# A change to a kernel

A Trainium2 kernel in Tile. Each change is traced through the code before it is run; then its result is given, and at the end why.

## The inputs

From the reference program:

~~~python
D_MODEL = 1024
BATCH = 1
SEQ = 256
DEPTH = 1
CHUNK = 64
N_META = 16
Q_BLOCK = 128
HEAD_DIM = 64
N_HEADS_FOX = 8
N_HEADS_SB = 8
WIDTH_FOX = N_HEADS_FOX * HEAD_DIM
WIDTH_SB = N_HEADS_SB * HEAD_DIM
D_FF = 2816
CONV_WIDTH = 3
EPS = 1e-6
SPLIT_SIZES = (WIDTH_FOX, WIDTH_FOX, WIDTH_FOX, N_HEADS_FOX,
               WIDTH_SB, WIDTH_SB, WIDTH_SB, D_MODEL, D_MODEL)
PROJ_WIDTH = sum(SPLIT_SIZES)
SPLIT_POINTS = tuple(sum(SPLIT_SIZES[:i + 1]) for i in range(len(SPLIT_SIZES) - 1))
PLE_DIM = 256
N_DIFF_HEADS = 8
DIFF_HEAD_DIM = 64
DIFF_V_DIM = 2 * DIFF_HEAD_DIM
N_RET_HEADS = 4
RET_KEY_DIM = 128
RET_VAL_DIM = 2 * RET_KEY_DIM
D_FF_2 = 4 * D_MODEL
RET_CHUNK = 128
DIFF_QK_W = N_DIFF_HEADS * 2 * DIFF_HEAD_DIM
DIFF_V_W = N_DIFF_HEADS * DIFF_V_DIM
RET_QK_W = N_RET_HEADS * RET_KEY_DIM
RET_V_W = N_RET_HEADS * RET_VAL_DIM
D_IN = sum(IN_SPLITS)
_drawn_inputs = setup_inputs
def setup_inputs(seed=0):
    out = dict(first_inputs(seed))
    for name, value in second_inputs(seed + 1).items():
        if name != "x":
            out[name + "_2"] = value
    return out
def setup_inputs(seed=0):
    import zlib
    import numpy as np
    out = dict(_drawn_inputs(seed))
    spreads = {}
    factors = {'conv_b': 3.039,
     'g_mix_2': 5.298,
     'lam_q1_2': 200.0,
     'lam_k1_2': 5.993,
     'lam_q2_2': 40.84,
     'lam_k2_2': 23.877,
     'g_diff_sub_2': 190.3,
     'g_ret_sub_2': 37.996,
     'g_mlp_2': 13.837,
     'g_ple_2': 200.0,
     'w_ple_gate_2': 31.568,
     'p_2': 8.0,
     'w_ple_2': 8.0}
    for name, (base, spread) in spreads.items():
        noise = np.random.default_rng([zlib.crc32(name.encode()), seed]).standard_normal(out[name].shape)
        drawn = base * np.exp(spread * noise) if base else spread * noise
        out[name] = __import__('jax').numpy.asarray(drawn.astype(out[name].dtype))
    for name, factor in factors.items():
        out[name] = (out[name] * factor).astype(out[name].dtype)
    return out
~~~

## The kernel

This version passes the check below. Parts that the changes do not touch are left out, as marked.

~~~python
from contextlib import ExitStack
import numpy as np
import concourse.bass as bass
import concourse.bass_isa as bass_isa
import concourse.tile as tile
from concourse import mybir
from concourse._compat import with_exitstack
F32 = mybir.dt.float32
F32R = mybir.dt.float32r
BF16 = mybir.dt.bfloat16
AF = mybir.ActivationFunctionType
ALU = mybir.AluOpType
AX = mybir.AxisListType
PSUM = bass.MemoryType.PSUM
P = 128
D = 1024
KD = D // P
L1 = 272
T0 = 14
NQ = L1 - T0
N2 = 256
FF1 = 2816
KF1 = FF1 // P
FF2 = 4096
KF2 = FF2 // P
EPS = 1e-6
NEG = -1.0e30
BIG = 2.0 ** 120
LAM_INIT = 0.2
SLAB = 8 * 264
SIGMOID = "sigmoid_and_others"
EXP_LN = "natural_log_exp_and_others"
AHEAD = 2
RAW = 5
WARM = 10
TOK1 = ((0, 128), (128, 128), (256, 16))
TOKQ = ((0, 86), (86, 86), (172, 86))
TOK2 = ((0, 128), (128, 128))
def f32(ap):
    return ap.bitcast(F32)
class Weights:
    def __init__(self, nc, raw, hi, lo, plan):
        self.nc, self.rawp, self.hip, self.lop = nc, raw, hi, lo
        self.plan = plan
        self.raw, self.parts = {}, {}
        self.loaded = 0
        self.units = 0
        self.todo = []
        self.at = 0
        self.share = self.lows = 0
    def load(self, upto):
        while self.loaded < min(upto, 2 * len(self.plan)):
            i, half = divmod(self.loaded, 2)
            src, nk, ncol = self.plan[i]
            k0, k1 = (nk // 2, nk) if half else (0, nk // 2)
            t = self.rawp.tile([P, SLAB // 2], F32, tag="raw", name="raw")
            v = t[:, :(k1 - k0) * ncol].rearrange("p (k c) -> p k c", k=k1 - k0)
            self.nc.sync.dma_start(v, src[k0 * P:k1 * P, :].rearrange("(k p) c -> p k c", p=P))
            self.raw[self.loaded] = t
            self.loaded += 1
    def split_unit(self):
        i, half = divmod(self.units, 2)
        if i >= len(self.plan):
            return
        _, nk, ncol = self.plan[i]
        if half == 0:
            self.parts[i] = (self.hip.tile([P, SLAB], F32R, tag="whi", name="whi"),
                             self.lop.tile([P, SLAB], F32R, tag="wlo", name="wlo"))
        hi, lo = self.parts[i]
        k0 = (nk // 2) * half
        k1 = nk if half else nk // 2
        a, b = k0 * ncol, k1 * ncol
        w = self.raw.pop(self.units)[:, :b - a]
        self.nc.scalar.activation(hi[:, a:b], w, AF.Copy)
        self.todo.append((lo[:, a:b], w, hi[:, a:b]))
        self.units += 1
    def finish(self, idle=False):
        for lo, w, hi in self.todo:
            self.lows += 1
            idle = idle or self.share and self.lows % self.share == 0
            eng = self.nc.gpsimd if idle else self.nc.vector
            eng.tensor_tensor(lo, w, f32(hi), ALU.subtract)
        self.todo = []
        self.load(self.units + RAW)
    def start(self, n=None):
        lead = self.units - 2 * self.at
        for _ in range(min(2 * AHEAD - lead, n or (2 if lead < 2 else 1))):
            self.split_unit()
    def pump(self, n=None):
        self.start(n)
        self.finish()
    def next(self):
        i = self.at
        while self.units < 2 * (i + 1):
            self.split_unit()
            self.finish()
        self.at = i + 1
        _, nk, ncol = self.plan[i]
        hi, lo = self.parts.pop(i)
        return (hi[:, :nk * ncol].rearrange("p (k c) -> p k c", k=nk),
                lo[:, :nk * ncol].rearrange("p (k c) -> p k c", k=nk))
class Side:
    def __init__(self):
        self.evacs, self.first = [], []
        self.active, self.queue = [], []
        self.clock = 0
        self.due = 0
    def add(self, gen, gap=2.0):
        self.queue.append((gen, gap))
    @staticmethod
    def step(gens):
        keep = []
        for g in gens:
            try:
                next(g)
                keep.append(g)
            except StopIteration:
                pass
        return keep
    def evac(self):
        self.first = self.step(self.first)
        keep = []
        for stage, g in sorted(self.evacs, key=lambda e: e[0]):
            if self.step([g]):
                keep.append((stage + 1, g))
        self.evacs = keep
    def tick(self):
        self.clock += 1
        self.active = self.step(self.active)
        if self.queue and self.clock >= self.due:
            g, gap = self.queue.pop(0)
            self.due = max(self.due + gap, self.clock + gap - 0.75)
            self.active += self.step([g])
    def flush(self):
        while self.evacs:
            self.evac()
    def drain(self):
        while self.queue or self.active:
            self.tick()
# ... lines 140 to 144 left out
):
    nc = tc.nc
    ctx.enter_context(tc.manual_schedule())
    cp = ctx.enter_context(tc.tile_pool(name="const", bufs=1))
    up = ctx.enter_context(tc.tile_pool(name="act", bufs=1))
    rawp = ctx.enter_context(tc.tile_pool(name="rawp", bufs=RAW))
    hip = ctx.enter_context(tc.tile_pool(name="hip", bufs=3))
    lop = ctx.enter_context(tc.tile_pool(name="lop", bufs=3))
    tp = ctx.enter_context(tc.tile_pool(name="tmp", bufs=2))
    sp = ctx.enter_context(tc.tile_pool(name="small", bufs=2))
    mmp = ctx.enter_context(tc.tile_pool(name="mm", bufs=4, space=PSUM))
    atp = ctx.enter_context(tc.tile_pool(name="at", bufs=4, space=PSUM))
    V, A, T, G = nc.vector, nc.scalar, nc.tensor, nc.gpsimd
    w_in, w_in_2 = w_in[0], w_in_2[0]
    plan = []
    def cols(w, c0, n, k0=0, nk=KD):
        plan.append((w[k0 * P:(k0 + nk) * P, c0:c0 + n], nk, n))
    def all_cols(w, c0, width, step=256, nk=KD):
        for c in range(c0, c0 + width, step):
            cols(w, c, step, 0, nk)
    cols(w_in, 1024, 256)
    cols(w_in, 1280, 264)
# ... lines 167 to 195 left out
    all_cols(w_ple_gate[0], 0, D)
    ws = Weights(nc, rawp, hip, lop, plan)
    side = Side()
    def unit(tag, dtype=F32, shape=(P, KD, N2)):
        return up.tile(list(shape), dtype, tag=tag, name=tag)
    tab = cp.tile([P, 256], F32, name="tab")
# ... lines 202 to 204 left out
    gc = cp.tile([P, 256], F32, name="gc")
# ... lines 206 to 209 left out
    A.dma_start(htok[0:16, 0, :], meta)
    nc.sync.dma_start(htok[16:128, 0, :half], x0[0:112, :half])
    A.dma_start(htok[:, 1, :half], x0[112:240, :half])
    nc.sync.dma_start(tab, table[:, 0:256])
    nc.sync.dma_start(grow[0:32, 0, :], norm_gains[0].rearrange("a (k p) -> (a k) p", p=P))
    A.dma_start(htok2[0:16, :], x0[240:256, :])
    ws.load(1)
    nc.sync.dma_start(htok[16:128, 0, half:], x0[0:112, half:])
    A.dma_start(htok[:, 1, half:], x0[112:240, half:])
    ws.load(RAW)
    A.preload_act_table_set(EXP_LN)
    for r0, ap in ((0, g_mix[0]), (8, g_diff[0]), (9, g_ret[0].rearrange("h (a p) -> (h a p)", p=P)),
                   (17, g_mlp[0]), (25, g_ple[0]), (33, g_final)):
# ... lines 223 to 230 left out
    dist = cp.tile([P, 384], F32, name="dist")
    G.dma_start(dist, table[:, 1092:1476])
    bf = cp.tile([8, 1], F32, name="bf")
    G.dma_start(bf, b_forget.rearrange("a h -> h a"))
    lamv = cp.tile([1, 4, 64], F32, name="lamv")
    for i, ap in enumerate((lam_q1, lam_q2, lam_k1, lam_k2)):
        G.dma_start(lamv[:, i, :], ap)
    ones = cp.tile([P, P], F32, name="ones")
    nones = cp.tile([P, P], F32, name="nones")
    trir = cp.tile([P, P], F32R, name="trir")
    ss0 = cp.tile([P, 3], F32, name="ss0")
    epsc = cp.tile([P, 1], F32, name="epsc")
    ccol = cp.tile([P, 3, 8], F32, name="ccol")
    identb = cp.tile([P, P], BF16, name="identb")
    maskb = cp.tile([P, 2, 418], BF16, name="maskb")
# ... lines 246 to 252 left out
    def bank(pool, tag):
        return pool.tile([P, 512], F32, tag=tag, name=tag)
    def at():
        return bank(atp, "at")
    def mm():
        return bank(mmp, "mm")
    def mul(o, a, b):
        V.tensor_tensor(o, a, b, ALU.mult)
    def add(o, a, b):
        V.tensor_tensor(o, a, b, ALU.add)
    def stt(o, a, s, b, op0=ALU.mult, op1=ALU.mult):
        V.scalar_tensor_tensor(out=o, in0=a, scalar=s, in1=b, op0=op0, op1=op1)
    def split(hi, lo, src):
        A.activation(hi, src, AF.Copy)
        V.tensor_tensor(lo, src, f32(hi), ALU.subtract)
    def split_gain(hi, lo, src, g):
        A.activation(hi, src, AF.Identity, scale=g)
        stt(lo, src, g, f32(hi), ALU.mult, ALU.subtract)
    def mm3(ps, sh, sl, mh, ml, first, last, part=None):
        if part != 1:
            T.matmul(ps, sh, mh, start=first, stop=False)
            T.matmul(ps, sl, mh, start=False, stop=False)
        if part != 0:
            T.matmul(ps, sh, ml, start=False, stop=last)
    def feat_tile(ps, W, c, m, X, k, kx, s0, n, first, last, part=None):
        mm3(ps[:m, :n], W[0][:, k, c:c + m], W[1][:, k, c:c + m],
            X[0](kx)[:, s0:s0 + n], X[1](kx)[:, s0:s0 + n], first, last, part)
    def chunks(hi, lo):
        return (lambda k: hi[:, k, :]), (lambda k: lo[:, k, :])
    def rstd_narrow(ss, rows, c, invn, cap=False):
        y0 = sp.tile([P, 16], F32, tag="ny", name="ny")[:rows, :c]
        t = sp.tile([P, 16], F32, tag="nt", name="nt")[:rows, :c]
        y = sp.tile([P, 16], F32, tag="nr", name="nr")[:rows, :c]
        hv = sp.tile([P, 16], F32, tag="nh", name="nh")[:rows, :c]
        if cap:
            v = sp.tile([P, 16], F32, tag="nv", name="nv")[:rows, :c]
            keep = sp.tile([P, 16], F32, tag="nk", name="nk")[:rows, :c]
            V.tensor_scalar(out=keep, in0=ss, scalar1=BIG, scalar2=None, op0=ALU.is_lt)
            V.tensor_scalar(out=v, in0=ss, scalar1=BIG, scalar2=invn, op0=ALU.min, op1=ALU.mult)
            V.tensor_scalar(out=v, in0=v, scalar1=EPS, scalar2=None, op0=ALU.add)
            low = sp.tile([P, 16], F32, tag="nl", name="nl")[:rows, :c]
            V.tensor_scalar(out=low, in0=v, scalar1=2.0 ** 60, scalar2=None, op0=ALU.is_le)
            stt(keep, low, 2.0 ** -32, keep, ALU.max, ALU.mult)
            stt(v, low, 2.0 ** -64, v, ALU.max, ALU.mult)
            A.activation(y0, v, AF.Ln)
            V.tensor_scalar(out=hv, in0=v, scalar1=-0.5, scalar2=None, op0=ALU.mult)
        else:
            A.activation(y0, ss, AF.Ln, bias=epsc[:rows, 0:1], scale=invn)
            V.tensor_scalar(out=hv, in0=ss, scalar1=-0.5 * invn, scalar2=-0.5 * EPS, op0=ALU.mult,
                            op1=ALU.add)
        A.activation(y0, y0, AF.Exp, scale=-0.5)
        if c <= 3:
            for i in range(c):
                stt(t[:, i:i + 1], y0[:, i:i + 1], y0[:, i:i + 1], hv[:, i:i + 1])
        else:
            mul(t, y0, y0)
            mul(t, t, hv)
        stt(y, t, 1.5, y0, ALU.add, ALU.mult)
        if cap:
            mul(y, y, keep)
        return y
    class Sums:
        def __init__(self, toks, count=KD, new=None, acc=False, early=False, mixed=False):
            self.toks, self.left, self.ps, self.new = toks, count, None, new or at
            self.acc, self.early, self.mixed, self.held = acc, early, mixed, None
        def tile(self, n):
            if self.acc and self.held is None:
                self.held = tp_tile("acc", n)
                return self.held
            return tp_tile("sq", n)
        def columns(self, sq):
            first = self.ps is None
            if first:
                self.ps = self.new()
            for i, (t0, n) in enumerate(self.toks):
                T.matmul(self.ps[:n, i:i + 1], sq[:, t0:t0 + n], ones[:, 0:1],
                         start=first and i == 0, stop=self.left == 0, skip_group_check=True)
        def add(self, sq):
            self.left -= 1
            if self.acc and self.left:
                if sq is not self.held:
                    eng = G if self.mixed and self.left % 2 else V
                    eng.tensor_tensor(self.held, self.held, sq, ALU.add)
                if self.left == 1 and self.early:
                    self.columns(self.held)
                return
            if self.acc and not self.early:
                self.columns(self.held)
            self.columns(sq)
        def rstd(self, invn=1.0 / D):
            rows = max(n for _, n in self.toks)
            n = len(self.toks)
            return rstd_narrow(self.ps[:rows, :n], rows, n, invn)
    def bcast(ps, y, toks):
        for i, (t0, n) in enumerate(toks):
            T.matmul(ps[:, t0:t0 + n], y[0:n, i:i + 1].to_broadcast([n, P]), ident[0:n, 0:n],
                     start=True, stop=True)
    def tp_tile(tag, n):
        if tag == "acc":
            return tp.tile([P, NQ], F32, tag="acc", name="acc", bufs=2)[:, :n]
        if n <= L1:
            return tp.tile([P, L1], F32, tag="s", name=tag, bufs=8)[:, :n]
        return tp.tile([P, 418], F32, tag="b", name=tag, bufs=7)[:, :n]
    def period(gen=None, finish=True):
        ws.start()
        side.evac()
        if gen is not None:
            side.evacs.append((0, gen))
        side.tick()
        if finish:
            ws.finish()
    def feat_tiles(slabs, X, s0, n):
        for _ in range(slabs):
            W = ws.next()
            for c in range(0, W[0].shape[2] - W[0].shape[2] % P, P):
                yield lambda ps, k, nk, part=None, W=W, c=c: feat_tile(
                    ps, W, c, P, X, k, k, s0, n, k == 0, k == nk - 1, part)
    def token_tiles(slabs, X):
        for _ in range(slabs):
            W = ws.next()
            for t in range(2):
                yield lambda ps, k, nk, part=None, W=W, ts=slice(t * P, (t + 1) * P): mm3(
                    ps[:, 0:256], X[0](k)[:, ts], X[1](k)[:, ts], W[0][:, k, :], W[1][:, k, :],
                    k == 0, k == nk - 1, part)
    def linear(tiles, nk, evac, wave=0, make=None, sums=None, after=None, settle=9, hold=0, pump=(2, 4)):
        j = 0
        if wave:
            for _ in range(settle):
                if side.evacs:
                    side.evac()
            got = [next(tiles) for _ in range(wave)]
            pss = [mm() for _ in got]
            sqs = []
            for k in range(nk):
                if make is not None:
                    sqs.append(make(k))
                for part in ((0, 1) if make is not None else (None,)):
                    for ps, f in zip(pss, got):
                        f(ps, k, nk, part)
                if sums is not None and k:
                    sums.add(sqs[k - 1])
                if make is None and k in pump:
                    ws.pump(1)
                if k == nk - 2:
                    side.flush()
            if sums is not None:
                sums.add(sqs[nk - 1])
            if after is not None:
                side.first = side.step([after])
            for ps in pss:
                side.evacs.append((0, evac(ps, j)))
                side.tick()
                j += 1
            if after is None:
                side.evac()
                ws.pump()
        for f in tiles:
            ps = mm()
            for k in range(nk):
                f(ps, k, nk)
                if k == 4 and side.first:
                    side.first = side.step(side.first)
            period(evac(ps, j), j + 1 != hold)
            j += 1
    def deep(groups, kall, X, n, evac, hold=False):
        side.flush()
        for g in range(groups):
            pss = [mm(), mm()]
            for k0 in range(0, kall, 8):
                W = ws.next()
                nk = min(8, kall - k0)
                for t in range(2):
                    for k in range(nk):
                        feat_tile(pss[t], W, t * P, P, X, k, k0 + k, 0, n,
                                  k0 + k == 0, k0 + k == kall - 1)
                    last = k0 + nk == kall
                    period(evac(pss[t], 2 * g + t) if last else None,
                           not hold or not last or 2 * g + t + 1 < 2 * groups)
    R = cp.tile([P, KD, NQ], F32, name="R")
    xh = unit("xh", F32R, (P, KD, L1))
    xl = unit("xl", F32R, (P, KD, L1))
    X1 = chunks(xh, xl)
    zb = cp.tile([P, 512], BF16, name="zb")
    V.memset(zb, 0.0)
    ps = mm()
    for _ in range(WARM):
# ... lines 439 to 445 left out
    T.transpose(gps[:, 0:32], grow[0:32, 0, :], ident[0:32, 0:32])
    A.activation(gc[:, 0:32], gps[:, 0:32], AF.Copy)
    def head_transpose(k):
        ps = at()
        ks = slice(k * P, (k + 1) * P)
        T.transpose(ps[:, 0:128], htok[:, 0, ks], ident)
        T.transpose(ps[:, 128:256], htok[:, 1, ks], ident)
        T.transpose(ps[:, 256:272], htok2[0:16, ks], ident[0:16, 0:16])
        return ps
    heads = {}
    junk = unit("u3", shape=(P, 2, D))
    def sumsq(o, src, acc):
        V.tensor_tensor_reduce(out=o, in0=src, in1=src, op0=ALU.mult, op1=ALU.add, scale=1.0,
                               scalar=0.0, accum_out=acc)
    sumsq(junk[0:16, 1], htok2[0:16, :], ss0[0:16, 2:3])
    def head_high(k):
        A.activation(xh[:, k, :], heads[k][:, 0:L1], AF.Identity, scale=gc[:, k:k + 1])
    def head_make(k):
        if k == 0:
# ... lines 465 to 469 left out
        if k + 1 < KD:
            head_high(k + 1)
        stt(xl[:, k, :], heads[k][:, 0:L1], gc[:, k:k + 1], f32(xh[:, k, :]), ALU.mult, ALU.subtract)
        A.activation(R[:, k, :], heads.pop(k)[:, T0:L1], AF.Copy)
        if k in (0, 4, 6):
            ws.split_unit()
        if k == 7:
            sumsq(junk[:, 1], htok[:, 1, :], ss0[:, 1:2])
            A.activation(junk[:, 0], htok[:, 0, :], AF.Square, accum_out=ss0[:, 0:1])
        if k in (1, 5, 7):
            ws.finish()
    rb = up.tile([P, L1], F32, tag="rbA", name="rb")
    rb8 = up.tile([P, NQ], F32, tag="rbB", name="rb8")
    def first_stats():
        y = rstd_narrow(ss0, P, 3, 1.0 / D)
        yield
        ps = at()
        bcast(ps, y, TOK1)
        A.activation(rb, ps[:, :L1], AF.Copy)
        A.activation(rb8, ps[:, T0:L1], AF.Copy, scale=0.125)
    def set_up():
        A.activation(maskb.rearrange("p a c -> p (a c)"), mask32, AF.Copy)
        A.activation(identb, ident, AF.Copy)
        A.activation(trir, ntri, AF.Copy)
        ps = at()
        T.transpose(ps[:, 32:73], grow[0:41, 1, :], ident[0:41, 0:41])
        T.transpose(ps[:, 73:161], grow[0:88, 2, :], ident[0:88, 0:88])
        T.transpose(ps[:, 161:249], grow[0:88, 3, :], ident[0:88, 0:88])
        A.activation(gc[:, 32:249], ps[:, 32:249], AF.Copy)
        V.tensor_scalar(out=gc[:, 40:41], in0=gc[:, 40:41], scalar1=1.0 - LAM_INIT, scalar2=None,
                        op0=ALU.mult)
        yield
    nlam = cp.tile([P, 1], F32, name="nlam")
    def lam_task():
        t = sp.tile([1, 2, 64], F32, tag="lt", name="lt")
        s = sp.tile([1, 4], F32, tag="ls", name="ls")
        mul(t, lamv[:, 0:2, :], lamv[:, 2:4, :])
        V.tensor_reduce(out=s[:, 0:2], in_=t, axis=AX.X, op=ALU.add)
        A.activation(s[:, 0:2], s[:, 0:2], AF.Exp)
        V.tensor_tensor(s[:, 2:3], s[:, 1:2], s[:, 0:1], ALU.subtract)
        V.tensor_scalar(out=s[:, 3:4], in0=s[:, 2:3], scalar1=-LAM_INIT, scalar2=None, op0=ALU.add)
        yield
        ps = at()
        T.matmul(ps[:, 0:1], ones[0:1, :], s[0:1, 3:4], start=True, stop=True)
        V.tensor_copy(nlam, ps[:, 0:1])
    G_MIX, G_DIFF, G_RET, G_MLP, G_PLE, G_FIN = 32, 40, 41, 49, 57, 65
    CW, CB = (73, 117, 161), 205
    def g1(i):
        return gc[:, i:i + 1]
# ... lines 519 to 524 left out
    def ev_v(ps, c, fox):
        vf = tp_tile("vf", L1)
        mul(vf, ps[:, :L1], rb)
        yield
        pt = at()
# ... lines 530 to 534 left out
        if fox:
            A.activation(vext[:, :, 2 * c, 0:64], v[:, :, 0:64], AF.Copy)
            A.activation(vext[:, :, 2 * c + 1, 64:128], v[:, :, 64:128], AF.Copy)
            A.activation(vext2[:, 2 * c, 0:64], pt[0:16, 256:320], AF.Copy)
# ... lines 539 to 546 left out
        V.tensor_scalar(out=nx, in0=nx, scalar1=-1.0, scalar2=bf, op0=ALU.mult, op1=ALU.subtract)
        A.activation(t, nx, AF.Abs)
        A.activation(t, t, AF.Exp, scale=-1.0)
        A.activation(t, t, AF.Ln, bias=1.0)
        yield
        stt(nx, nx, 0.0, t, ALU.max, ALU.add)
        V.tensor_tensor_scan(out=t, data0=nx, data1=nx, initial=0.0, op0=ALU.add, op1=ALU.bypass)
# ... lines 554 to 560 left out
    def ev_k(k):
        def go(ps, c):
            mul(k[:, c, :], ps[:, :L1], rb)
            yield
        return go
    def ev_q(q, task, gap):
        def go(ps, c):
            mul(q[:, c, :], ps[:, :NQ], rb8)
            side.add(task(2 * c), gap)
            side.add(task(2 * c + 1), gap)
            yield
        return go
    def scores(S, m, k, q, c, r):
        T.matmul(S[:, 0:418], identb, maskb[:, m, :], start=True, stop=False, skip_group_check=True)
        k, q = k[r:r + 64, c, :], q[r:r + 64, c, :]
        T.matmul(S[:, 0:258], k[:, 0:128], q, start=False, stop=False, skip_group_check=True)
        T.matmul(S[:, 258:402], k[:, 128:256], q[:, 114:258], start=False, stop=False,
                 skip_group_check=True)
        T.matmul(S[0:16, 402:418], k[:, 256:272], q[:, 242:258], start=False, stop=True,
                 skip_group_check=True)
    pair = {}
    def fox(h):
        c, r = h // 2, 64 * (h % 2)
        S = at()
# ... lines 585 to 587 left out
        V.tensor_scalar(out=m, in0=S[:, 0:258], scalar1=ccol[:, 0, h:h + 1], scalar2=None, op0=ALU.add)
# ... lines 589 to 600 left out
        ps = at()
# ... lines 602 to 619 left out
    def sbk(h):
        c, r = h // 2, 64 * (h % 2)
        S = at()
# ... lines 623 to 626 left out
        A.activation(a, a, AF.Exp, scale=-1.0)
        A.activation(a, a, AF.Ln, bias=1.0)
        stt(a, S[:, 0:418], 0.0, a, ALU.max, ALU.add)
        ah, al = [tp.tile([P, 418], F32R, tag="b", name="sp", bufs=7) for _ in range(2)]
# ... lines 631 to 642 left out
        ps = pair["s"]
# ... lines 644 to 653 left out
    def va_phase():
        W = None
        for i in range(2):
            units = ws.units
            W = W2 = None
            if i == 0:
# ... lines 660 to 662 left out
                for k in range(KD):
                    head_make(k)
                    if k == 0:
                        W = ws.next()
# ... lines 667 to 675 left out
            else:
                W = ws.next()
# ... lines 678 to 682 left out
        ps = mm()
# ... lines 684 to 686 left out
    def at_offset(evac, j0):
        return lambda ps, j: evac(ps, j + j0)
# ... lines 689 to 699 left out
    def ev_gate(ps, j):
        mul((ga if j < 8 else gb)[:, j % 8, :], ps[:, :NQ], rbq)
        yield
# ... lines 703 to 705 left out
    def sigmoids():
        A.preload_act_table_set(SIGMOID)
        for g in (ga, gb):
            for k in range(0, KD, 2):
                A.activation(g[:, k:k + 2, :], g[:, k:k + 2, :], AF.Sigmoid)
                yield
        A.preload_act_table_set(EXP_LN)
    side.active += side.step([sigmoids()])
    def ev_fox(ps, j):
        mul(ga[:, j, :], ps[:, :NQ], ga[:, j, :])
        yield
# ... lines 717 to 719 left out
    def ev_mix(ps, j):
        t = tp_tile("t", NQ)
        mul(t, ps[:, :NQ], gb[:, j, :])
        add(t, t, ga[:, j, :])
        A.activation(xh[:, j, 0:NQ], t, AF.Copy)
        yield
        (G if j < 6 else V).tensor_tensor(xl[:, j, 0:NQ], t, f32(xh[:, j, 0:NQ]), ALU.subtract)
    OB = (lambda k: Oh[:, 4 + k, :]), (lambda k: Ol[:, 4 + k, :])
# ... lines 728 to 737 left out
    def ev_raw(n, sums):
        def go(ps, j):
            sq = sums.tile(n)
            A.activation(sq, ps[:, :n], AF.Square)
            A.activation(raw[:, j, 0:n], ps[:, :n], AF.Copy)
            yield
            sums.add(sq)
        return go
    def p_prep():
        for k in range(2):
            ps = at()
            for t in range(2):
                T.transpose(ps[:, t * P:(t + 1) * P], ptok[:, t, k * P:(k + 1) * P], ident)
            yield
            split(ph[:, k, :], pl[:, k, :], ps[:, 0:N2])
        yield
        for k in range(2):
            split(pwh[:, k, :], pwl[:, k, :], pwr[:, k, 0:768])
            yield
        split(pw[:, 4:6, :], pw[:, 6:8, :], pwr[:, :, 768:1024])
    side.add(p_prep())
    sm = Sums(TOKQ, acc=True, early=True)
    linear(feat_tiles(4, X1, 0, NQ), KD, ev_raw(NQ, sm), wave=3, hold=KD)
    side.drain()
    ple = unit("ple", shape=(P, 2, D))
    def residual(sums, after, toks, off, n, gout, gnext, fill):
# ... lines 764 to 775 left out
        def res(k):
            return R[:, k, off:off + n]
        def normed(k, eng):
            t = tp_tile("t", n)
            stt(t, raw[:, k, 0:n], g1(gout + k), pb[:, :n])
            eng.tensor_tensor(res(k), res(k), t, ALU.add)
        def high(k):
            A.activation(hi[:, k, 0:n], res(k), AF.Identity, scale=g1(gnext + k))
            sqs[k] = after.tile(n)
            A.activation(sqs[k], res(k), AF.Square)
# ... lines 786 to 803 left out
    def next_rstd(sums, n, dst, box, table=None):
        y = box["y"] = sums.rstd()
        if table is not None:
            A.preload_act_table_set(table)
        yield
        ps = at()
        bcast(ps, y, sums.toks)
        for d, s in dst:
            A.activation(d, ps[:, :n], AF.Copy, scale=s)
# ... lines 813 to 838 left out
    rb2 = up.tile([P, NQ], F32, tag="rbC", name="rb2")
    conv = {}
    def ev_conv(ps, j):
# ... lines 842 to 847 left out
        t = tp.tile([P, 418], F32, tag="b", name="cv", bufs=7)[:, :N2]
# ... lines 849 to 861 left out
    ws.share = 4
    linear(feat_tiles(KF1, X2, 0, NQ), KD, ev_conv, wave=3, make=make, sums=s1,
           after=next_rstd(s1, NQ, [(rb2, 1.0)], box))
    ws.share = 0
    raw = unit("u7", shape=(P, KD, NQ))
    sf = Sums(TOK2, acc=True, early=True)
    deep(4, KF1, (lambda k: fh[k // 8][:, k % 8, :], lambda k: fl[k // 8][:, k % 8, :]), N2,
         ev_raw(N2, sf), hold=True)
    A.preload_act_table_set(EXP_LN)
    sx = Sums(TOK2, acc=True, mixed=True)
    X3, make = residual(sf, sx, TOK2, 2, N2, 24, G_MIX, ple_filler(
        (pw[:, 4:6, :], pw[:, 6:8, :]), 768, ([], [((0, 1), 768, 256)], [])))
    Rx = R[:, :, 2:258]
    rb3 = up.tile([P, N2], F32, tag="rbA", name="rb3")
    rbn = up.tile([P, N2], F32, tag="rbB", name="rbn")
    rbk = up.tile([P, N2], F32, tag="rbC", name="rbk")
    q2 = unit("u0")
    k2 = unit("u1")
    va = unit("u2", shape=(P, 2, D))
    u3 = unit("u3")
    qr, kr = u3[:, 0:4, :], u3[:, 4:8, :]
    vr = unit("u4", shape=(P, 2, D))
    yr = unit("u7", shape=(P, 2, D))
    ya = None
    def ev_to(dst, scale, j0=0, task=None):
        def go(ps, j):
            mul(dst[:, j0 + j, :], ps[:, :N2], scale)
            if task is not None:
                side.add(task(j0 + j), 3.0)
            yield
        return go
    def ev_tokens(dst):
        def go(ps, j):
            c, t = divmod(j, 2)
            A.activation(dst[:, t, c * 256:(c + 1) * 256], ps[:, 0:256], AF.Identity,
                         scale=r3[:, t:t + 1])
            yield
        return go
    ssd = cp.tile([P, 16], F32, name="ssd")
    ssr = cp.tile([P, 8], F32, name="ssr")
    def diff(h):
        al = tp_tile("al", 384)
        A.activation(al, dist, AF.Copy, scale=float(2.0 ** -(h + 1)))
        S = [at(), at()]
        for a, b in ((0, 128), (128, 384)):
            for c in range(2):
                q, k = q2[64 * c:64 * c + 64, h, :], k2[64 * c:64 * c + 64, h, :]
                T.matmul(S[c][:, a:b], q[:, a:a + 128], k[:, 0:b - a], start=True, stop=True)
        yield
        nl = [tp_tile("nl", 384), tp_tile("nl", 384)]
        st = sp.tile([P, 8], F32, tag="st", name="st")
        for c in range(2):
            for t, (a, b) in enumerate(((0, 128), (128, 384))):
                i = 2 * c + t
                V.tensor_tensor_reduce(out=nl[c][:, a:b], in0=S[c][:, a:b], in1=al[:, a:b],
                                       op0=ALU.add, op1=ALU.min, scale=1.0, scalar=3.0e38,
                                       accum_out=st[:, i:i + 1])
                A.activation(nl[c][:, a:b], nl[c][:, a:b], AF.Exp, bias=st[:, i:i + 1], scale=-1.0,
                             accum_out=st[:, 4 + i:5 + i])
        yield
        rs = sp.tile([P, 4], F32, tag="rs", name="rs")
        V.reciprocal(rs, st[:, 4:8])
        V.tensor_scalar(out=rs[:, 2:4], in0=rs[:, 2:4], scalar1=nlam, scalar2=None, op0=ALU.mult)
        for t, (a, b) in enumerate(((0, 128), (128, 384))):
            V.tensor_scalar(out=nl[1][:, a:b], in0=nl[1][:, a:b], scalar1=rs[:, 2 + t:3 + t],
                            scalar2=None, op0=ALU.mult)
            stt(nl[0][:, a:b], nl[0][:, a:b], rs[:, t:t + 1], nl[1][:, a:b], ALU.mult, ALU.add)
        pt = at()
        for i in range(3):
            T.transpose(pt[:, i * P:(i + 1) * P], nl[0][:, i * P:(i + 1) * P], ident)
        yield
        aT = tp_tile("aT", 384)
        A.activation(aT, pt[:, 0:384], AF.Copy)
        ps = at()
        hs = slice(h * P, (h + 1) * P)
        T.matmul(ps[:, 0:128], aT[:, 0:128], va[:, 0, hs], start=True, stop=True)
        T.matmul(ps[:, 128:256], aT[:, 128:256], va[:, 0, hs], start=True, stop=False)
        T.matmul(ps[:, 128:256], aT[:, 256:384], va[:, 1, hs], start=False, stop=True)
        yield
        A.activation(ya[:, :, hs], ps[:, 0:256].rearrange("p (t c) -> p t c", t=2), AF.Copy)
        sq = tp_tile("sq", N2)
        V.tensor_scalar(out=sq, in0=ps[:, 0:256], scalar1=-2.0 ** 64, scalar2=2.0 ** 64, op0=ALU.max,
                        op1=ALU.min)
        yield
        for t in range(2):
            cs = slice(t * P, (t + 1) * P)
            A.activation(sq[:, cs], sq[:, cs], AF.Square, scale=2.0 ** -4,
                         accum_out=ssd[:, 2 * h + t:2 * h + t + 1])
    def scaled(y, r):
        for t in range(2):
            V.tensor_scalar(out=y[:, t, :], in0=y[:, t, :], scalar1=r[:, t:t + 1], scalar2=None,
                            op0=ALU.mult)
    def diff_norm():
        y = rstd_narrow(ssd, P, 16, 2.0, cap=True)
        yield
        ps = {}
# ... lines 958 to 968 left out
    def ret_norm():
        for _ in range(3):
            yield
        y = rstd_narrow(ssr, P, 8, 1.0 / 256)
        yield
        for k in range(KD):
            t = tp_tile("t", N2)
            A.activation(t, gr[:, k, :], AF.Sigmoid)
            mul(gr[:, k, :], gr[:, k, :], t)
            if k % 2:
                yield
        A.activation(gate_a, gate_a, AF.Sigmoid)
        ps = {}
        for i in range(6):
            if i < 4:
                scaled(yr[:, :, i * 256:(i + 1) * 256], y[:, 2 * i:2 * i + 2])
            if 0 < i < 5:
                ps[i] = at()
                for j in range(4):
                    e, t = divmod(j, 2)
                    c = (2 * i - 2 + e) * P
                    T.transpose(ps[i][:, j * P:(j + 1) * P], yr[:, t, c:c + P], ident)
            if i > 1:
                src = ps.pop(i - 1)
                for e in range(2):
                    k = 2 * i - 4 + e
                    t = tp_tile("t", N2)
                    stt(t, src[:, e * N2:(e + 1) * N2], g1(G_RET + k), gr[:, k, :])
                    split(yrh[:, k, :], yrl[:, k, :], t)
            yield
    def ret(h):
        dec = tp_tile("dec", 384)
        G.dma_start(dec, table[:, 1476 + 384 * h:1860 + 384 * h])
        S = at()
        T.matmul(S[:, 0:256], kr[:, h, 0:128], qr[:, h, :], start=True, stop=True)
        T.matmul(S[:, 256:384], kr[:, h, 128:256], qr[:, h, 128:256], start=True, stop=True)
        yield
        s = tp_tile("e", 418)[:, :384]
        mul(s, S[:, 0:384], dec)
        yield
        ps = at()
        vs = slice(h * 256, (h + 1) * 256)
        T.matmul(ps[:, 0:256], s[:, 0:128], vr[:, 0, vs], start=True, stop=True)
        T.matmul(ps[:, 256:512], s[:, 128:256], vr[:, 0, vs], start=True, stop=False)
        T.matmul(ps[:, 256:512], s[:, 256:384], vr[:, 1, vs], start=False, stop=True)
        yield
        A.activation(yr[:, :, vs], ps.rearrange("p (t c) -> p t c", t=2), AF.Copy)
        for t in range(2):
            A.activation(tp_tile("sq", N2), ps[:, t * N2:(t + 1) * N2], AF.Square,
                         accum_out=ssr[:, 2 * h + t:2 * h + t + 1])
        yield
    def ev_qk(ps, j):
        return ev_to(q2 if j < 2 else k2, rbn if j < 2 else rb3)(ps, j % 2)
    linear(feat_tiles(2, X3, 0, N2), KD, ev_qk, wave=3, make=make, sums=sx,
           after=next_rstd(sx, N2, [(rbn, -0.125), (rb3, 1.0), (rbk, 128.0 ** -0.5)], box))
    r3 = cp.tile([P, 2], F32, name="r3")
    V.tensor_copy(r3, box["y"])
    linear(token_tiles(4, X3), KD, ev_tokens(va))
    side.flush()
    ya = unit("u5", shape=(P, 2, D))
    side.add(diff(0), 3.0)
    side.add(diff(1), 3.0)
    for j in (2, 4, 6):
        linear(feat_tiles(1, X3, 0, N2), KD, ev_to(q2, rbn, j))
        linear(feat_tiles(1, X3, 0, N2), KD, ev_to(k2, rb3, j, diff))
    linear(feat_tiles(2, X3, 0, N2), KD, ev_to(qr, rb3))
    linear(feat_tiles(2, X3, 0, N2), KD, ev_to(kr, rbk))
    linear(token_tiles(4, X3), KD, ev_tokens(vr))
    side.flush()
    for h in range(4):
        side.add(ret(h))
    gr = unit("u6")
    linear(feat_tiles(4, X3, 0, N2), KD, ev_to(gr, rb3))
    yah = unit("u0", F32R)
    yal = unit("u1", F32R)
    gate_a = unit("u2")
    side.add(diff_norm(), 1.0)
    yrh = unit("u3", F32R)
    linear(feat_tiles(4, X3, 0, N2), KD, ev_to(gate_a, rb3))
    side.flush()
    side.drain()
    yrl = unit("u5", F32R)
    side.add(ret_norm(), 1.0)
    gate_r = unit("u4")
    linear(feat_tiles(4, X3, 0, N2), KD, ev_to(gate_r, rb3))
    side.flush()
    def ev_brd(ps, j):
        mul(gate_a[:, j, :], ps[:, :N2], gate_a[:, j, :])
        yield
    linear(feat_tiles(4, chunks(yah, yal), 0, N2), KD, ev_brd)
    side.drain()
    A.activation(gate_r, gate_r, AF.Sigmoid)
    A.preload_act_table_set(EXP_LN)
    mh = unit("xh", F32R, (P, KD, L1))
    ml = unit("xl", F32R, (P, KD, L1))
    def ev_brr(ps, j):
        t = tp_tile("t", NQ)[:, :N2]
        mul(t, ps[:, :N2], gate_r[:, j, :])
        add(t, t, gate_a[:, j, :])
        A.activation(mh[:, j, 0:N2], t, AF.Copy)
        yield
        V.tensor_tensor(ml[:, j, 0:N2], t, f32(mh[:, j, 0:N2]), ALU.subtract)
    linear(feat_tiles(4, chunks(yrh, yrl), 0, N2), KD, ev_brr)
    side.flush()
    xh = unit("u3", F32R)
    xl = unit("u5", F32R)
    def ev_x(hi, lo, scale, gain, sums, turn=None):
        def go(ps, j):
            r = Rx[:, j, :]
            if scale is None:
                add(r, ps[:, :N2], r)
            else:
                t = tp_tile("t", N2)
                mul(t, ps[:, :N2], scale)
                add(r, r, t)
            A.activation(hi[:, j, :], r, AF.Identity, scale=g1(gain + j))
            sq = sums.tile(N2)
            A.activation(sq, r, AF.Square)
            yield
            stt(lo[:, j, :], r, g1(gain + j), f32(hi[:, j, :]), ALU.mult, ALU.subtract)
            if turn is not None:
                turn(j, r)
            sums.add(sq)
        return go
    s2 = Sums(TOK2, acc=True)
    linear(feat_tiles(4, chunks(mh, ml), 0, N2), KD, ev_x(xh, xl, None, G_MLP, s2), wave=3)
    gh = [unit(f"u{i}", F32R) for i in (0, 1, 2, 4)]
    gl = [unit(f"u{i}", F32R) for i in (6, 7)]
    rbs = up.tile([P, N2], F32, tag="rbA", name="rbs")
    def ev_ff1(ps, j):
        t = tp_tile("t", NQ)[:, :N2]
        A.activation(t, ps[:, :N2], AF.Relu)
        hi, lo = gh[j // 8][:, j % 8, :], gl[j // 8][:, j % 8, :]
        mul(t, t, t)
        A.activation(hi, t, AF.Copy)
        yield
        V.tensor_tensor(lo, t, f32(hi), ALU.subtract)
    side.evac()
    gl += [unit(t, F32R, (P, KD, L1))[:, :, 0:N2] for t in ("xh", "xl")]
    linear(feat_tiles(16, chunks(xh, xl), 0, N2), KD, ev_ff1, wave=3, settle=0)
    side.flush()
    def square_rb():
        yield from next_rstd(s2, N2, [(rbs, 1.0)], box)
        mul(rbs, rbs, rbs)
    side.add(square_rb())
    xh2 = unit("u3", F32R)
    xl2 = unit("u5", F32R)
    ob = []
    def turn(j, r):
        if j == 0:
            ob.extend([at() for _ in range(4)])
        for t in range(2):
            T.transpose(ob[2 * t + j // 4][:, (j % 4) * P:(j % 4 + 1) * P], r[:, t * P:(t + 1) * P],
                        ident)
    s3 = Sums(TOK2, KD, mm, True)
    deep(4, KF2, (lambda k: gh[k // 8][:, k % 8, :], lambda k: gl[k // 8][:, k % 8, :]), N2,
         ev_x(xh2, xl2, rbs, G_PLE, s3, turn))
    side.evac()
    gfin = unit("u0", shape=(P, D))
    G.dma_start(gfin, g_final[None, :].to_broadcast([P, D]))
    yo = unit("u1", shape=(P, 2, D))
    ssp = cp.tile([P, 8], F32, name="ssp")
    def gate_rstd():
        box["y"] = s3.rstd()
        A.preload_act_table_set(SIGMOID)
        yield
    def ev_ple_gate(ps, j):
        c, t = divmod(j, 2)
        cs = slice(c * 256, (c + 1) * 256)
        g = tp_tile("t", N2)
        A.activation(g, ps[:, :N2], AF.Sigmoid, scale=box["y"][:, t:t + 1])
        if j == 7:
            A.preload_act_table_set(EXP_LN)
        yield
        mul(g, g, ple[:, t, cs])
        add(g, ob[2 * t + c // 2][:, (c % 2) * 256:(c % 2 + 1) * 256], g)
        yield
        sq = tp_tile("sq", N2)
        if j == 7:
            sumsq(sq, g, ssp[:, 4 * t + c:4 * t + c + 1])
        else:
            A.activation(sq, g, AF.Square, accum_out=ssp[:, 4 * t + c:4 * t + c + 1])
        mul(yo[:, t, cs], g, gfin[:, cs])
    linear(token_tiles(4, chunks(xh2, xl2)), KD, ev_ple_gate, wave=3, settle=0, after=gate_rstd())
    for _, gen in side.evacs:
        for _ in gen:
            pass
    ss = sp.tile([P, 2], F32, tag="sf", name="sf")
    V.tensor_reduce(out=ss, in_=ssp.rearrange("p (t c) -> p t c", t=2), axis=AX.X, op=ALU.add)
    y = rstd_narrow(ss, P, 2, 1.0 / D)
    for i in range(4):
        t, cs = i // 2, slice((i % 2) * 512, (i % 2 + 1) * 512)
        if i == 1:
            A.activation(yo[:, t, cs], yo[:, t, cs], AF.Copy, scale=y[:, t:t + 1])
        else:
            V.tensor_scalar(out=yo[:, t, cs], in0=yo[:, t, cs], scalar1=y[:, t:t + 1], scalar2=None,
                            op0=ALU.mult)
        nc.sync.dma_start(out[0, t * P:(t + 1) * P, cs], yo[:, t, cs])
def _table():
    p = np.arange(P, dtype=np.float64)[:, None]
    t = np.zeros((P, 3012), np.float64)
    t[:, 0:128] = np.eye(P)
    t[:, 128:256] = -(p >= np.arange(P)[None, :]).astype(np.float64)
    q = np.concatenate([np.arange(T0, L1), np.arange(128, L1), np.arange(256, L1)])[None, :]
    s = p + np.concatenate([np.zeros(258), np.full(144, 128.0), np.full(16, 256.0)])[None, :]
    t[:, 256:674] = np.where((s <= q) & (s < L1), 0.0, NEG)
    t[:, 674:1092] = np.where((s < q) & (s < L1), 0.0, NEG)
    d = np.concatenate([p - np.arange(128)[None, :], p + 128 - np.arange(256)[None, :]], axis=1)
    t[:, 1092:1476] = np.where(d >= 0, d, -NEG)
    for h in range(4):
        lg = np.log(1.0 - 2.0 ** (-5.0 - h))
        r = np.concatenate([np.arange(256)[None, :] - p, np.arange(128)[None, :] - p], axis=1)
        t[:, 1476 + 384 * h:1860 + 384 * h] = np.where(r >= 0, np.exp(lg * np.maximum(r, 0)), 0.0)
    return t.astype(np.float32)
_INS = ['x', 'meta_tokens', 'norm_gains', 'w_in', 'b_forget', 'w_o_fox', 'w_o_sb', 'w_out', 'w_up',
        'conv_w', 'conv_b', 'w_down', 'p_2', 'g_mix_2', 'w_in_2', 'lam_q1_2', 'lam_k1_2', 'lam_q2_2',
        'lam_k2_2', 'g_diff_sub_2', 'g_ret_sub_2', 'w_branch_diff_2', 'w_branch_ret_2', 'w_out_2',
        'g_mlp_2', 'w_ff1_2', 'w_ff2_2', 'g_ple_2', 'w_ple_gate_2', 'w_ple_2', 'g_final_2', 'table']
_OUTS = [((1, 256, 1024), 'float32')]
def kernel(**inputs):
    import concourse.bacc as _bacc
    import concourse.tile as _tile
    from concourse import mybir as _mybir
    from concourse.bass_utils import run_bass_kernel_spmd as _run
    inputs = dict(inputs, table=_table())
    nc = _bacc.Bacc("TRN2", target_bir_lowering=False, num_devices=1)
    arrays, args = {}, []
    for name in _INS:
        a = np.ascontiguousarray(inputs[name])
        arrays[f"in_{name}_dram"] = a
        args.append(nc.dram_tensor(f"in_{name}_dram", a.shape, _mybir.dt.from_np(a.dtype), kind="ExternalInput").ap())
    for i, (shape, dtype) in enumerate(_OUTS):
        dt = _mybir.dt.from_np(np.dtype(dtype))
        args.append(nc.dram_tensor(f"out_{i}_dram", shape, dt, kind="ExternalOutput").ap())
# ... lines 1203 to 1207 left out
~~~

## The check

Each version is built for the chip and then run in the instruction-level simulator with its race detector on. The run must end, and the outputs must be finite and agree with the reference within bounds. A version can fail by a data race, a semaphore race, a deadlock, NaN or inf, wrong values, a read of memory that it has not written, or a refusal by the build. The simulator fills memory that was never written with NaN and refuses most reads of bytes that still belong to an earlier tile. Tile gives a tile its slot at its first write; tiles of one tag take their slots in the order in which the code first writes them, while other ready work may be reordered; a deadlock over slots is found when the kernel is built.

## Change 1, to the kernel above

~~~diff
--- before.py
+++ after.py
@@ -36,6 +36,8 @@
 TOK1 = ((0, 128), (128, 128), (256, 16))
 TOKQ = ((0, 86), (86, 86), (172, 86))
 TOK2 = ((0, 128), (128, 128))
+BY_COLS = [(c, t) for c in range(4) for t in range(2)]
+GATES = BY_COLS[:4] + [(2, 0), (3, 0), (2, 1), (3, 1)]
 def f32(ap):
     return ap.bitcast(F32)
 class Weights:
@@ -367,13 +369,14 @@
             for c in range(0, W[0].shape[2] - W[0].shape[2] % P, P):
                 yield lambda ps, k, nk, part=None, W=W, c=c: feat_tile(
                     ps, W, c, P, X, k, k, s0, n, k == 0, k == nk - 1, part)
-    def token_tiles(slabs, X):
-        for _ in range(slabs):
-            W = ws.next()
-            for t in range(2):
-                yield lambda ps, k, nk, part=None, W=W, ts=slice(t * P, (t + 1) * P): mm3(
-                    ps[:, 0:256], X[0](k)[:, ts], X[1](k)[:, ts], W[0][:, k, :], W[1][:, k, :],
-                    k == 0, k == nk - 1, part)
+    def token_tiles(order, X):
+        W = {}
+        for c, t in order:
+            if c not in W:
+                W[c] = ws.next()
+            yield lambda ps, k, nk, part=None, W=W[c], ts=slice(t * P, (t + 1) * P): mm3(
+                ps[:, 0:256], X[0](k)[:, ts], X[1](k)[:, ts], W[0][:, k, :], W[1][:, k, :],
+                k == 0, k == nk - 1, part)
     def linear(tiles, nk, evac, wave=0, make=None, sums=None, after=None, settle=9, hold=0, pump=(2, 4)):
         j = 0
         if wave:
@@ -1023,7 +1026,7 @@
            after=next_rstd(sx, N2, [(rbn, -0.125), (rb3, 1.0), (rbk, 128.0 ** -0.5)], box))
     r3 = cp.tile([P, 2], F32, name="r3")
     V.tensor_copy(r3, box["y"])
-    linear(token_tiles(4, X3), KD, ev_tokens(va))
+    linear(token_tiles(BY_COLS, X3), KD, ev_tokens(va))
     side.flush()
     ya = unit("u5", shape=(P, 2, D))
     side.add(diff(0), 3.0)
@@ -1033,7 +1036,7 @@
         linear(feat_tiles(1, X3, 0, N2), KD, ev_to(k2, rb3, j, diff))
     linear(feat_tiles(2, X3, 0, N2), KD, ev_to(qr, rb3))
     linear(feat_tiles(2, X3, 0, N2), KD, ev_to(kr, rbk))
-    linear(token_tiles(4, X3), KD, ev_tokens(vr))
+    linear(token_tiles(BY_COLS, X3), KD, ev_tokens(vr))
     side.flush()
     for h in range(4):
         side.add(ret(h))
@@ -1133,37 +1136,40 @@
         A.preload_act_table_set(SIGMOID)
         yield
     def ev_ple_gate(ps, j):
-        c, t = divmod(j, 2)
+        c, t = GATES[j]
         cs = slice(c * 256, (c + 1) * 256)
         g = tp_tile("t", N2)
         A.activation(g, ps[:, :N2], AF.Sigmoid, scale=box["y"][:, t:t + 1])
-        if j == 7:
+        if c == 3:
             A.preload_act_table_set(EXP_LN)
-        yield
+        else:
+            yield
         mul(g, g, ple[:, t, cs])
         add(g, ob[2 * t + c // 2][:, (c % 2) * 256:(c % 2 + 1) * 256], g)
-        yield
         sq = tp_tile("sq", N2)
-        if j == 7:
-            sumsq(sq, g, ssp[:, 4 * t + c:4 * t + c + 1])
-        else:
-            A.activation(sq, g, AF.Square, accum_out=ssp[:, 4 * t + c:4 * t + c + 1])
+        acc = ssp[:, 4 * t + c:4 * t + c + 1]
+        if c < 3:
+            yield
+            A.activation(sq, g, AF.Square, accum_out=acc)
+            mul(yo[:, t, cs], g, gfin[:, cs])
+            return
+        sumsq(sq, g, acc)
         mul(yo[:, t, cs], g, gfin[:, cs])
-    linear(token_tiles(4, chunks(xh2, xl2)), KD, ev_ple_gate, wave=3, settle=0, after=gate_rstd())
-    for _, gen in side.evacs:
+        ss = sp.tile([P, 1], F32, tag="sf", name="sf")
+        V.tensor_reduce(out=ss, in_=ssp[:, 4 * t:4 * t + 4], axis=AX.X, op=ALU.add)
+        y = rstd_narrow(ss, P, 1, 1.0 / D)
+        if t == 0:
+            A.preload_act_table_set(SIGMOID)
+        V.tensor_scalar(out=yo[:, t, 0:512], in0=yo[:, t, 0:512], scalar1=y, scalar2=None,
+                        op0=ALU.mult)
+        nc.sync.dma_start(out[0, t * P:(t + 1) * P, 0:512], yo[:, t, 0:512])
+        A.activation(yo[:, t, 512:1024], yo[:, t, 512:1024], AF.Copy, scale=y)
+        nc.sync.dma_start(out[0, t * P:(t + 1) * P, 512:1024], yo[:, t, 512:1024])
+        yield
+    linear(token_tiles(GATES, chunks(xh2, xl2)), KD, ev_ple_gate, wave=3, settle=0, after=gate_rstd())
+    for _, gen in sorted(side.evacs, key=lambda e: -e[0]):
         for _ in gen:
             pass
-    ss = sp.tile([P, 2], F32, tag="sf", name="sf")
-    V.tensor_reduce(out=ss, in_=ssp.rearrange("p (t c) -> p t c", t=2), axis=AX.X, op=ALU.add)
-    y = rstd_narrow(ss, P, 2, 1.0 / D)
-    for i in range(4):
-        t, cs = i // 2, slice((i % 2) * 512, (i % 2 + 1) * 512)
-        if i == 1:
-            A.activation(yo[:, t, cs], yo[:, t, cs], AF.Copy, scale=y[:, t:t + 1])
-        else:
-            V.tensor_scalar(out=yo[:, t, cs], in0=yo[:, t, cs], scalar1=y[:, t:t + 1], scalar2=None,
-                            op0=ALU.mult)
-        nc.sync.dma_start(out[0, t * P:(t + 1) * P, cs], yo[:, t, cs])
 def _table():
     p = np.arange(P, dtype=np.float64)[:, None]
     t = np.zeros((P, 3012), np.float64)
~~~

### Trace

1. The diff, hunk by hunk.
 - Constants: `BY_COLS` = (0,0),(0,1),(1,0),(1,1),(2,0),(2,1),(3,0),(3,1). `GATES` = (0,0),(0,1),(1,0),(1,1),(2,0),(3,0),(2,1),(3,1).
 - `token_tiles(order, X)`: takes a list of (c, t) and keeps slabs in a dict `W`; touches the tags whi, wlo and raw.
 - The `va` and `vr` calls: pass `BY_COLS`.
 - `ev_ple_gate`: (c, t) comes from `GATES[j]`, and the yields move. For c == 3 the row reduce, `rstd_narrow`, scaling and output DMAs happen inside the generator; touches `ssp`, `yo`, and tags sf, ny, nt, nr, nh, s.
 - End: the remaining generators run highest stage first, and the old final reduce and store loop is removed.

2. `BY_COLS` in the `va` and `vr` calls. The old loop fetched a slab and yielded t = 0, 1; the new one fetches on first sight of c and yields the same pairs. `W=W[c]` is bound as a default at yield time, so each lambda keeps its own slab. The calls to `ws.next()` fall at the same points, and the evacuation there still uses `divmod(j, 2)`, which matches. These two calls are unchanged in effect.

3. Could the `GATES` order deadlock on weight slots? `hip` and `lop` have 3 buffers. Call the last four slabs s0 to s3. The wave takes (0,0),(0,1),(1,0), as before, so s0 and s1 are fetched and the pumping inside the wave is identical. Tile j=3 uses s1, j=4 fetches s2, j=5 fetches s3, j=6 uses s2, j=7 uses s3. s3 takes the slot of s0, whose last reader is j=1, in the wave. Nothing that j=1 needs comes after s3. In `next()` the loop `while self.units < 2 * (i + 1)` supplies missing units, and `split_unit` returns at the end of the plan. Both live slabs fit, and no cycle forms.

4. Operands of the new instructions. `V.tensor_reduce(out=ss, in_=ssp[:, 4*t:4*t+4])` has shape [128,4] to [128,1] in SBUF. `rstd_narrow(ss, P, 1, 1.0 / D)` goes through the `c <= 3` arm with [128,1] slices. `y` is [128,1], used as `scalar1` and as an activation `scale`, both per-partition forms; the Trainium skill allows a [P, 1] operand for either engine. `Copy` with a pointer scale was used in the removed code as well, with `y[:, t:t + 1]`. The tag sf shrinks to one column. These are legal.

5. Activation tables. For c == 3 the order on the scalar engine is Sigmoid, load of EXP_LN, Ln, Exp, then for t == 0 a load of SIGMOID, then Copy. The next Sigmoid (j=6) then finds its set, while Square and Copy need no particular one in the printed code's own usage. No function is left without its table here.

6. Who writes each column of `ssp` before the new reduce? Question: are the c = 0, 1, 2 columns for that t written, in code order, before the c = 3 generator reads them? The steps come from `side.evac()`: `for stage, g in sorted(self.evacs, key=lambda e: e[0])`, so stage 0 goes first, and each survivor becomes `stage + 1`. `period` calls `side.evac()` and only then appends the new generator at stage 0. A c < 3 generator needs three steps: Sigmoid; `mul` and `add`; then Square with `accum_out=acc` and the `yo` write. A c == 3 generator does everything in its first step.

7. The schedule by hand.
 - After the wave: j0, j1, j2 sit at stage 0; `after` is set, so no evac follows.
 - Tile j=3: at k == 4 `gate_rstd` finishes. Period: j0, j1, j2 step 1; j3 appended.
 - j=4 period: j3 step 1, then j0, j1, j2 step 2; j4 appended.
 - j=5 period: j4 step 1, j3 step 2, j0, j1, j2 step 3 (writes `ssp` columns 0, 4, 1); j5 appended.
 - j=6 period: j5, at stage 0, goes first and runs its whole body; then j4 step 2, then j3 step 3 (column 5); j6 appended.
 - j=7 period: j6 step 1, j5 ends, j4 step 3 (column 2); j7 appended.

8. Following j5 = (3, 0): it writes column 3 by `sumsq`, then reduces `ssp[:, 0:4]`. Columns 0 (j0), 1 (j2) and 3 are written. Column 2 belongs to j4 = (2, 0), whose Square is emitted one period later. `ssp = cp.tile([P, 8], F32, name="ssp")` has no memset and no other writer. With no earlier writer there is nothing for the reduce to depend on; the later Square is ordered after the read, as a write after a read. Column 2 is therefore unwritten on every schedule.

9. The same step also reads `yo[:, 0, 512:1024]` in the `Copy` scaling. Columns 512:768 come from j4's `mul(yo[:, t, cs], ...)`, again one period later. `yo` is on tag u1, previously held by `gh`, so those bytes are an earlier tile's. The DMA of that half follows with them. This second fault lies behind the reduce.

10. Is t = 1 sound? At the end, j6 is at stage 1 and j7 at stage 0. The new `sorted(..., key=lambda e: -e[0])` exhausts j6 first (column 6 written), then j7. Columns 4 (j1), 5 (j3), 6 and 7 are all there. The final loop exhausts j6 before it starts j7, but `Side.evac` gives j4 only its second of three steps in the period in which j5 runs its whole body, so only t = 0 misses its column.

11. Remaining places. The PSUM `ob` banks are read by the same addresses `ob[2 * t + c // 2]`. `ple` at (t, cs) is indexed with the matching pair. The four output DMAs cover both rows and both halves once each. Nothing further is found.

12. Weighing. Steps 8 and 9 are certain by emission order. The first met is the reduce over `ssp[:, 0:4]` with column 2 never written; the stale `yo` bytes come after. The forecast is a failure by a read of unwritten memory, with NaN as the nearby alternative label.

Verdict before the run: it reads memory that it has not written, or goes out of bounds (chance of passing: 3 in 100).

### Result

The version read memory that it had not written, or went out of bounds.

~~~text
RuntimeError: Attempt to read data for sbuf tensor ssp_10811 (id: 1068) accessed memory that's partially uninitialized
~~~

## Trying a fix

Steps 7 and 8 found this fault: the message's `ssp_10811` is the `ssp` tile, partly uninitialized because j5 reduces `ssp[:, 0:4]` one period before j4 writes column 2. A repair has to finish j4 first and keep the early row 0; step 9's `yo` read needs the same order.

~~~diff
--- before.py
+++ after.py
@@ -1141,8 +1141,7 @@
         g = tp_tile("t", N2)
         A.activation(g, ps[:, :N2], AF.Sigmoid, scale=box["y"][:, t:t + 1])
+        yield
         if c == 3:
             A.preload_act_table_set(EXP_LN)
-        else:
-            yield
         mul(g, g, ple[:, t, cs])
         add(g, ob[2 * t + c // 2][:, (c % 2) * 256:(c % 2 + 1) * 256], g)
@@ -1150,5 +1149,6 @@
         acc = ssp[:, 4 * t + c:4 * t + c + 1]
         if c < 3:
-            yield
+            if c < 2:
+                yield
             A.activation(sq, g, AF.Square, accum_out=acc)
             mul(yo[:, t, cs], g, gfin[:, cs])
~~~

j4 now ends in its second step, in the j=6 period, while j5 only runs its Sigmoid there. In the j=7 period j6 runs its Sigmoid, then j5 loads EXP_LN, reduces four written columns and scales complete `yo` halves. The final loop finishes j6 before j7. By count, the 8 slots of tag s and 2 of nr are enough. A table or slot surprise is the remaining, smaller risk. Chance of passing: 91 in 100.

The patched version passed the check.

The pass agrees with the patched order worked out above, and the table or slot trouble that was left open as a risk did not appear; the patched version was not run on a chip. The patch cures the fault. It gives up one period of the early row 0 reduce and the step between `add` and Square for c == 2. Two yields ahead of the c == 3 body would also serve, but would put that reduce in the final loop. Neither hunk was tested alone.

## Why change 1 failed

In straight code such as this kernel's, with no dependency added by hand, a read depends only on writes that the code emits before it. Here emission order is set by `side.evac()`, which takes the youngest stage first, and by the number of yields in each generator. Before the change the final reduce and the scaling of `yo` stood after the loop that exhausts every generator, so all their inputs had been emitted.

By the code a chip would be harmed: the rstd for t = 0 would include a stale column, and the row half sent out would lack j = 4's `yo` columns. Not run.

The trace in hindsight. Steps 6 to 8 decided it, and they hold. The run settles the doubt in step 12 between an unwritten read and NaN.

The second fault, in step 9, is absent from the patched version, because j = 4 emits its `yo` write in its second step, a period before j = 5 scales that half. No run shows that fault by itself. No deciding step rested on left-out lines.

To carry over. When a staged generator reads what its siblings write, and a change moves its read, their writes or the order in which they start, run the stepping order by hand, with its sort key, and check that each sibling's writing step is emitted before that read.
